# A change to a kernel

A Trainium2 kernel in Tile. Each change is traced through the code before it is run; then its result is given, and at the end why.

## The inputs

From the reference program:

~~~python
D_MODEL = 1024
BATCH = 1
SEQ = 2048
DEPTH = 1
DEC_BATCH = 8
DEC_SEQ = 1
PAST_LEN = 512
PAGE_SIZE = 128
D_MIX = D_MODEL
D_ATT = D_MIX // 2
D_CHK = D_MIX - D_ATT
HEAD_DIM = 64
N_HEADS = D_ATT // HEAD_DIM
CHUNK = 128
CH_GROUP = 128
N_GROUPS = D_CHK // CH_GROUP
Q_BLOCK = 128
EPS = 1e-6
SCALE = HEAD_DIM ** -0.5
SPLIT_IDX = (D_ATT, 2 * D_ATT, 3 * D_ATT, 3 * D_ATT + N_HEADS, 4 * D_ATT + N_HEADS,
             4 * D_ATT + N_HEADS + D_CHK, 4 * D_ATT + N_HEADS + 2 * D_CHK)
D_IN = 4 * D_ATT + N_HEADS + 3 * D_CHK
kernel_name = 'hymba_fox_chunk_gmlp_decode_step'
_drawn_inputs = setup_inputs
def setup_inputs(seed: int = 0) -> dict:
    key = jax.random.key(seed)
    ks = jax.random.split(key, 16)
    f32 = jnp.float32
    n_pages = PAST_LEN // PAGE_SIZE
    n_used = DEC_BATCH * n_pages
    n_phys = n_used + (n_used + 3) // 4
    nrm = jax.random.normal
    x_prompt = nrm(ks[0], (BATCH, SEQ, D_MODEL), f32)
    x_sample = nrm(ks[1], (DEC_BATCH, DEC_SEQ, D_MODEL), f32)
    cache_k = nrm(ks[2], (DEPTH, n_phys, PAGE_SIZE, N_HEADS, HEAD_DIM), f32)
    cache_v = nrm(ks[3], (DEPTH, n_phys, PAGE_SIZE, N_HEADS, HEAD_DIM), f32)
    cache_logf = jax.nn.log_sigmoid(3.0 + nrm(ks[4], (DEPTH, n_phys, PAGE_SIZE, N_HEADS), f32))
    page_table = jax.random.permutation(ks[5], n_phys)[:n_used].reshape(DEC_BATCH, n_pages).astype(jnp.int32)
    g_norm = 1.0 + 0.02 * nrm(ks[6], (DEPTH, D_MODEL), f32)
    w_in = nrm(ks[7], (DEPTH, D_MODEL, D_IN), f32) * D_MODEL ** -0.5
    b_f = 3.0 + 0.5 * nrm(ks[8], (DEPTH, N_HEADS), f32)
    g_q = 1.0 + 0.02 * nrm(ks[9], (DEPTH, HEAD_DIM), f32)
    g_k = 1.0 + 0.02 * nrm(ks[10], (DEPTH, HEAD_DIM), f32)
    g_v = 1.0 + 0.02 * nrm(ks[11], (DEPTH, D_CHK), f32)
    w_s = nrm(ks[12], (DEPTH, N_GROUPS, CHUNK, CHUNK), f32) * CHUNK ** -0.5
    b_s = 1.0 + 0.1 * nrm(ks[13], (DEPTH, N_GROUPS, CHUNK), f32)
    w_out = nrm(ks[14], (DEPTH, D_MIX, D_MODEL), f32) * D_MIX ** -0.5
    return {'x_prompt': x_prompt, 'x_sample': x_sample, 'cache_k': cache_k, 'cache_v': cache_v,
            'cache_logf': cache_logf, 'page_table': page_table, 'g_norm': g_norm, 'w_in': w_in,
            'b_f': b_f, 'g_q': g_q, 'g_k': g_k, 'g_v': g_v, 'w_s': w_s, 'b_s': b_s, 'w_out': w_out}
def setup_inputs(seed=0):
    import zlib
    import numpy as np
    out = dict(_drawn_inputs(seed))
    spreads = {}
    factors = {'cache_logf': 3.08, 'g_norm': 2.721, 'g_q': 25.047, 'g_v': 7.463}
    for name, (base, spread) in spreads.items():
        noise = np.random.default_rng([zlib.crc32(name.encode()), seed]).standard_normal(out[name].shape)
        drawn = base * np.exp(spread * noise) if base else spread * noise
        out[name] = __import__('jax').numpy.asarray(drawn.astype(out[name].dtype))
    for name, factor in factors.items():
        out[name] = (out[name] * factor).astype(out[name].dtype)
    return out
~~~

## The kernel

This version passes the check below. Parts that the changes do not touch are left out, as marked.

~~~python
from contextlib import ExitStack
from itertools import chain
import concourse.bass as bass
import concourse.tile as tile
from concourse import bass_utils, mybir
from concourse.masks import make_identity
from concourse._compat import with_exitstack
F32 = mybir.dt.float32
F32R = mybir.dt.float32r
BF16 = mybir.dt.bfloat16
I32 = mybir.dt.int32
AF = mybir.ActivationFunctionType
# ... lines 13 to 16 left out
P = 128
SEQ = 2048
D = 1024
KT = D // P
NT = SEQ // P
NH = 8
HD = 64
NG = 4
EPS = 1e-6
SCALE = HD ** -0.5
BIG = 1e30
DB = 8
NPG = 4
D_IN = 3592
# ... lines 31 to 53 stand in the diff
PAIRS = (14,)
KSTART = 8
PACE = 800.0
SSTART = 10000.0
NBET = 2
GLAG = 2500.0
RLAG = 2800.0
LAG2 = [0.0] * 14 + [1500.0, 6000.0]
TLAG = 1300.0
TLAG0 = 1300.0
ACLAG = 5000.0
@with_exitstack
def hymba_step(ctx, tc, x_prompt, x_sample, cache_k, cache_v, cache_logf, page_table, g_norm, w_in,
# ... lines 67 to 72 left out
    xs = x_sample.rearrange("b s d -> (b s) d")
    w = w_in[0]
    wo = w_out[0]
# ... lines 76 to 87 left out
    const = ctx.enter_context(tc.tile_pool(name="const", bufs=1))
    big = ctx.enter_context(tc.tile_pool(name="big", bufs=16))
    med = ctx.enter_context(tc.tile_pool(name="med", bufs=11))
    wk = ctx.enter_context(tc.tile_pool(name="wk", bufs=WK))
    sm = ctx.enter_context(tc.tile_pool(name="sm", bufs=12))
    dr = ctx.enter_context(tc.tile_pool(name="dr", bufs=1, space=DRAM))
    cnt = [0]
    def tname(t):
        cnt[0] += 1
        return f"{t}_{cnt[0]}"
    def s8(dt=F32, t="s8"):
        return big.tile([P, 2048], dt, tag="s8", name=tname(t))
    def s4(dt=F32, t="s4"):
        return med.tile([P, D], dt, tag="s4", name=tname(t))
    def raw2():
        return med.tile([P, 512], F32, tag="raw", bufs=3, name=tname("raw"))
    def s2(dt=F32, t="s2"):
        return wk.tile([P, 512], dt, tag="t2", name=tname(t))
    def small(n):
        return sm.tile([P, 8], F32, tag="sm", name=tname("sm"))[:, :n]
    pool_of = {}
    def bank(tag, n=512):
        pool, bufs = pool_of[tag]
        return pool.tile([P, n], F32, tag=tag, bufs=bufs, name=tname(tag))
    class Pe:
        clock = 0.0
        waiting = []
        given = 0
        decode, side, steps = 1e12, 1e12, None
    def pe(ns):
        Pe.clock += ns
    def later(ns, fn):
        Pe.given += 1
        Pe.waiting.append((Pe.clock + ns, Pe.given, fn))
        Pe.waiting.sort(key=lambda w_: w_[:2])
    def pump(all_=False):
        while Pe.waiting and (all_ or Pe.waiting[0][0] <= Pe.clock):
            Pe.waiting.pop(0)[2]()
        if not all_ and Pe.clock >= Pe.side:
            m = next(mgen)
            mdone[0] += m
# ... lines 129 to 134 stand in the diff
    def transpose(out, in_, idn):
        nc.tensor.transpose(out, in_, idn)
        pe(109)
    ctx.enter_context(tc.manual_schedule(engines={mybir.EngineType.PE}))
    zero1 = const.tile([P, 1], F32, name="zero1")
    nc.vector.memset(zero1, 0.0)
    nc.scalar.activation(sm.tile([P, 8], F32, tag="sm", name="junk0")[:, :1], zero1, AF.Square, bias=zero1)
    ident = const.tile([P, P], F32, name="ident")
    make_identity(nc, ident)
    identb = const.tile([P, P], BF16, name="identb")
    nc.vector.tensor_copy(identb, ident)
    maskf = s2(t="maskf")[:, :P]
# ... lines 147 to 151 left out
    maskg = s2(t="maskg")[:, :P]
# ... lines 153 to 159 left out
    gT = const.tile([P, KT], F32, name="gT")
# ... lines 161 to 163 left out
    gvT = const.tile([P, NG], F32, name="gvT")
    bsb = const.tile([P, NG, P], F32, name="bsb")
    w00 = const.tile([DB, NG], F32, name="w00")
    fz_all = const.tile([P, NT, NH], F32, name="fz_all")
    last = const.tile([NH, 4], F32, name="last")
    wst = s4(F32R, "wst").rearrange("s (g t) -> s g t", g=NG)
    hTs = const.tile([P, KT, 40], F32R, name="hTs")
# ... lines 171 to 174 left out
    mT = dr.tile([512, SEQ], F32, name="mT")
    zT = dr.tile([512, SEQ], F32, name="zT")
# ... lines 177 to 183 left out
    tiny = dr.tile([3, DB, NH], F32, name="tiny")
# ... lines 185 to 189 left out
    def split(hi, lo, src, eng):
        if eng == "act":
            nc.scalar.copy(hi, src)
        elif eng == "dve":
            nc.vector.tensor_copy(hi, src)
        else:
            nc.gpsimd.tensor_scalar(hi, src, 1.0, 0.0, op0=ALU.mult, op1=ALU.add)
        nc.vector.tensor_tensor(lo, src, hi.bitcast(F32), op=ALU.subtract)
# ... lines 198 to 202 left out
        nc.vector.scalar_tensor_tensor(lo, src, g, hi.bitcast(F32), op0=ALU.mult, op1=ALU.subtract)
# ... lines 204 to 224 left out
    def load_unit(segs, raws=None, between=None):
        n = sum(m for _, m in segs)
        out = []
        for k in range(KT):
            if k % 2 == 0:
                hi, lo = (s4(F32R, t)[:, :2 * n].rearrange("p (k f) -> p k f", k=2) for t in ("wh", "wl"))
            raw = (raws[k] if raws else raw2())[:, :n]
# ... lines 232 to 241 left out
    def norm_tile(xa, xv, rows=P):
# ... lines 243 to 258 left out
    def turn_tile(i, hv):
# ... lines 260 to 263 left out
        for b in range(2):
            hi, lo = hT[c][b]
            pt = bank("tp")
# ... lines 267 to 272 left out
    def turn_sample(hv):
        pt = bank("tp")
# ... lines 275 to 287 left out
    def tok_products(unit, n, i):
        t = slice((i % 4) * P, (i % 4 + 1) * P)
        po = bank("acc")
        for k in range(KT):
            wh, wl = unit[k]
            hi, lo = (a[:, k % 4, t] for a in hT[i // 4][k // 4])
# ... lines 294 to 312 left out
    def norm_factors(src, n, width, rows=P):
        sq = s2(t="sq")[:rows, :n * width]
        nc.scalar.activation(sq, src, AF.Square, bias=zero1[:rows])
        ss = small(n)[:rows]
        nc.vector.tensor_reduce(ss, sq.rearrange("p (n d) -> p n d", n=n), axis=AX.X, op=ALU.add)
        return rstd_of(ss, n, rows, 1.0 / width)
    def scaled(src, r, n, width, rows=P):
        o = s2(t="nrm")[:rows]
        ov = o[:, :n * width].rearrange("p (n d) -> p n d", n=n)
        nc.vector.tensor_tensor(ov, src.rearrange("p (n d) -> p n d", n=n),
                                r.unsqueeze(2).to_broadcast([rows, n, width]), op=ALU.mult)
        return o, ov
    def mul_g(ov, a, b, gap, width, rows=P):
        nc.vector.tensor_tensor(ov[:, a:b], ov[:, a:b], gap.unsqueeze(1).to_broadcast([rows, b - a, width]),
                                op=ALU.mult)
    def qkv_tile(u, unit, i):
        po = yield from tok_products(unit, 392 if u == 3 else 384, i)
        t0 = i * P
# ... lines 331 to 335 left out
        if m:
# ... lines 337 to 339 left out
            def scale():
# ... lines 341 to 347 left out
                def turn():
                    pt = bank("tp")
                    for j in range(m // 2):
                        transpose(pt[:, j * P:(j + 1) * P], o[:, j * P:(j + 1) * P], ident)
                    hi, lo = s2(F32R, "qkh")[:, :cols], s2(F32R, "qkl")[:, :cols]
                    split(hi, lo, pt[:, :cols], "act")
                    for src, dst in ((hi, qk_hi), (lo, qk_lo)):
                        nc.sync.dma_start(dst[f0:f0 + cols, t0:t0 + P].rearrange("(j p) t -> p j t", p=P),
                                          src.rearrange("p (j t) -> p j t", t=P).bitcast(F32))
# ... lines 357 to 368 left out
    def gv_tile(unit, i):
        po = yield from tok_products(unit, 512, i)
        r = norm_factors(po, NG, P)
        hi, lo = s2(F32R, "gvh"), s2(F32R, "gvl")
        def scale():
            o, _ = scaled(po, r, NG, P)
            split(hi, lo, o, "act")
        def mix():
            mx = s2(t="mx")
            mx3 = mx.rearrange("c (g t) -> c g t", g=NG)
            for b in range(2):
# ... lines 380 to 384 left out
                for g2 in range(2):
                    g = 2 * b + g2
                    nc.vector.scalar_tensor_tensor(mx3[:, g], pm[:, g2, :P], gvT[:, g:g + 1], bsb[:, g],
                                                   op0=ALU.mult, op1=ALU.add)
                    nc.vector.scalar_tensor_tensor(mx3[:, g], pm[:, g2, P:], gvT[:, g:g + 1], mx3[:, g],
                                                   op0=ALU.mult, op1=ALU.add)
            nc.sync.dma_start(mixT[:, i * P:(i + 1) * P].rearrange("(g c) t -> c g t", c=P), mx3)
        later(RLAG, scale)
        later(LAG + LAG2[i], mix)
    def feat_steps(po, unit, f0, cp):
        for k in range(KT):
            wh, wl = unit[k]
            a, b = wh[:, f0:f0 + P], wl[:, f0:f0 + P]
            hi, lo = (t[:, k % 4] for t in hT[cp][k // 4])
            mm(po, a, hi, k == 0, False, 216)
            mm(po, a, lo, False, False, 216)
            mm(po, b, hi, False, k == KT - 1, 216)
            yield 648
    def twice_silu(po):
        th, sz = s2(t="th"), s2(t="sz")
        nc.scalar.activation(th, po, AF.Tanh, bias=zero1, scale=0.5)
        nc.vector.scalar_tensor_tensor(sz, th, 1.0, po, op0=ALU.add, op1=ALU.mult)
# ... lines 407 to 409 left out
    def u_steps(unit, f0, f, cp, tag, mx):
        nc.sync.dma_start(mx, cols_of(mixT, f, cp))
        po = bank(tag)
        yield from feat_steps(po, unit, f0, cp)
        nc.vector.scalar_tensor_tensor(mx, mx, 0.5, po, op0=ALU.mult, op1=ALU.mult)
    def zc_steps(unit, f0, f, cp, tag, mx):
        po = bank(tag)
        yield from feat_steps(po, unit, f0, cp)
        sz = twice_silu(po)
        nc.gpsimd.tensor_tensor(mx, mx, sz, op=ALU.mult)
        nc.sync.dma_start(cols_of(mT, f, cp), mx)
    def za_steps(unit, f0, f, cp, tag):
        po = bank(tag)
        yield from feat_steps(po, unit, f0, cp)
        nc.sync.dma_start(cols_of(zT, f, cp), twice_silu(po))
    def gates():
        ones8 = s2(t="ones8")[:NH]
        nc.vector.memset(ones8, 1.0)
        for r in range(2, 4):
            for b in range(4):
                nc.sync.dma_start(kx[:, r, b * 512:(b + 1) * 512], ones8)
        lf = s2(t="lf")[:, :NT * NH]
        lf3 = lf.rearrange("p (n h) -> p n h", h=NH)
        steps = log_sigmoid(lf, fz_all.rearrange("p n h -> p (n h)"), P, NT * NH, lambda n: s2(t="lsig")[:, :n])
        def step():
            if next(steps, 1) is None:
                later(GLAG, step)
# ... lines 437 to 456 stand in the diff
    am_s = dr.tile([B, D], F32, name="am_s")
    z_s = dr.tile([B, 512], F32, name="z_s")
    o_s = dr.tile([B, NPG, NH * 576], F32, name="o_s")
    def silu2(z):
        th = s2(t="th")[:B]
        nc.scalar.activation(th, z, AF.Tanh, bias=zero1[:B], scale=0.5)
        nc.vector.scalar_tensor_tensor(th, th, 1.0, z, op0=ALU.add, op1=ALU.mult)
        return th
    def from_ps(o, n=512):
        t = s2(t="ps")[:B, :n]
# ... lines 467 to 487 stand in the diff
        for (gi, o) in ((0, OQ), (1, OK)):
            src = from_ps(o)
            yield 5000
            r = norm_factors(src, NH, HD, rows=B)
            yield 3000
            t, ov = scaled(src, r, NH, HD, rows=B)
            mul_g(ov, 0, NH, gqk[:B, gi], HD, rows=B)
            qk.append(t)
        qn, kn = qk
# ... lines 497 to 499 left out
        t = s2(t="qk")[:B]
        nc.vector.tensor_tensor(t, qn, kn, op=ALU.mult)
        sself = small(NH)[:B]
        nc.vector.tensor_reduce(sself, t.rearrange("p (n d) -> p n d", n=NH), axis=AX.X, op=ALU.add)
        fz2 = small(NH)[:B]
        nc.sync.dma_start(fz2, p_s[:, OF:OF + NH])
        yield 3000
        nc.sync.dma_start(tiny[1], sself)
        nc.vector.tensor_tensor(fz2, fz2, bfb[:B], op=ALU.add)
        lf2 = small(NH)[:B]
        for _ in log_sigmoid(lf2, fz2, B, NH, small):
# ... lines 511 to 513 left out
        nc.sync.dma_start(tiny[0], lf2)
    dmas = [None, None]
    def page_loads(b, gs, jobs):
        prev = dmas.pop(0)
        for g in gs:
            at = pt_sb[0:1, b * NPG + g:b * NPG + g + 1]
            with (tc.issue_after(prev.ins) if prev is not None else ExitStack()):
                reg = nc.sync.value_load(at, min_val=0, max_val=n_phys - 1)
            for src, dst in jobs:
                ins = nc.sync.dma_start(dst(g), src[bass.ds(reg, 1)].rearrange("o p f -> (o p) f"))
        dmas.append(ins)
    def gates_and_scores(t):
        return (t[:, i * NPG * BH:(i + 1) * NPG * BH].rearrange("p (n m) -> p n m", n=NPG) for i in range(2))
    def decode_scores():
        keep = s2(t="keep")
        lfp, sc = gates_and_scores(keep)
        for b in range(B):
            hs = slice(b * NH, (b + 1) * NH)
            qb = s2(t="qb")
            nc.sync.dma_start(qb, q_s[b].partition_broadcast(P))
            for g in range(NPG):
                kb = s2(t="kb")
                page_loads(b, (g,), [(ck, lambda g: kb), (clf, lambda g: lfp[:, g, hs])])
                nc.gpsimd.tensor_tensor(kb, kb, qb, op=ALU.mult)
                nc.vector.tensor_reduce(sc[:, g, hs], kb.rearrange("p (n d) -> p n d", n=NH), axis=AX.X, op=ALU.add)
                yield DEC[0]
        nc.sync.dma_start(kept, keep)
    def decode_attention():
        keep = s8(t="keep")
        nc.sync.dma_start(keep[:, :512], kept)
# ... lines 544 to 550 stand in the diff
        for g in range(NPG):
            transpose(pt[:BH, g * P:(g + 1) * P], lfp[:, g], ident)
        nc.scalar.copy(lfT, pt[:BH])
        nc.vector.tensor_tensor_scan(cc, one, lfT, 0.0, op0=ALU.mult, op1=ALU.add)
        pt = bank("tp")
        for g in range(NPG):
# ... lines 557 to 571 stand in the diff
        nc.vector.tensor_tensor(own[:, 7:8], own[:, 4:5], own[:, 6:7], op=ALU.mult)
        nc.sync.dma_start(tiny[2].rearrange("b (h o) -> (b h) o", o=1), own[:, 7:8])
        yield DEC[1]
        pt = bank("tp")
        for g in range(NPG):
            transpose(pt[:, g * BH:(g + 1) * BH], lg[:, g * P:(g + 1) * P], ident[:BH, :BH])
        nc.scalar.copy(prT[:, :, :BH], pt[:, :NPG * BH].rearrange("p (n m) -> p n m", n=NPG))
        for b in range(B):
            hs = slice(b * NH, (b + 1) * NH)
            vb = s8(t="vb").rearrange("p (g f) -> p g f", g=NPG)
            page_loads(b, range(NPG), [(cv, lambda g: vb[:, g])])
            def summed(b=b, vb=vb):
                po = bank("tp")
                for g in range(NPG):
                    mm(po[g * 32:(g + 1) * 32], prT[:, g, b * NH:b * NH + 32], vb[:, g], True, True, 216)
                t = s2(t="ob")
                nc.scalar.copy(t, po)
                for g in range(NPG):
                    nc.sync.dma_start(o_s[b, g, :NH * 512].rearrange("(n f) -> n f", n=NH), t[g * 32:g * 32 + NH])
            later(DEC[3], summed)
            yield DEC[2]
    def decode_out():
        am = s4(t="am")[:B]
        a2 = am[:, :512]
# ... lines 596 to 613 stand in the diff
        p3 = pt[:, :KT * B].rearrange("p (k t) -> p k t", k=KT)
# ... lines 615 to 622 stand in the diff
            for k in range(KT):
                wh, wl = wo_hl[k, f]
                mm(po[:40], amT[:, k], wh, k == 0, False, 216)
                mm(po[:40], amT[:, k], wl, False, k == KT - 1, 216)
            t = s2(t="so")[:B]
            nc.scalar.copy(t, po[32:32 + B])
            nc.vector.tensor_tensor(t, t, po[:B], op=ALU.add)
            xf = xys[:, f * 512:(f + 1) * 512]
            nc.vector.tensor_tensor(xf, t, xf, op=ALU.add)
# ... lines 632 to 650 stand in the diff
            units.append(nxt)
            if n + 1 < len(jobs):
                nxt = fill_weights(jobs[n + 1][0])
# ... lines 654 to 659 stand in the diff
                elif n % 3 == 1:
                    mxs[cp] = s2(t="mxu")
                    yield from u_steps(unit, 0, f, cp, "fl", mxs[cp])
# ... lines 663 to 668 stand in the diff
            yield 0
            yield from zc_steps(units[1], 0, f, cp, "fl", mx)
            if cp == 3:
                break
            yield 0
            while "k1" not in heads.get(NH - 1, {}):
                yield -1
            load_out_weights(0)
    def fillers():
        yield from filler()
        load_out_weights(1)
        yield from out_tiles()
    fgen = fillers()
    debt, hold = [0.0], [0.0]
    def fill(ns):
        debt[0] += ns
        while debt[0] > 0 and Pe.clock >= hold[0]:
            got = next(fgen, None)
            if got is None or got < 0:
                debt[0] = 0.0
                return
            if got == 0:
                hold[0] = Pe.clock + FGAP
            debt[0] -= got
    def load_keys(h):
        k2 = s8(F32R, "k2")
# ... lines 695 to 698 left out
    def load_values(hd):
        k1 = s8(F32R, "k1")
# ... lines 701 to 704 left out
        vst = s4(t="vst").rearrange("p (n e) -> p n e", e=HD)
        nc.sync.dma_start(vst, v_st[h])
        hd.update(k1=k1, vst=vst)
# ... lines 708 to 712 left out
    def load_queries(h, c):
        while (h, c) not in shifted:
            if next(mgen, None) is None:
                pump(all_=True)
        t = s4(F32R, "q2")
        a, cs = h * HD, slice(c * 512, (c + 1) * 512)
        nc.sync.dma_start(t[:HD, :512].bitcast(F32), qk_hi[a:a + HD, cs])
        nc.sync.dma_start(t[HD:, :512].bitcast(F32), qk_hi[a:a + HD, cs])
        nc.sync.dma_start(t[:HD, 512:].bitcast(F32), qk_lo[a:a + HD, cs])
        nc.sync.dma_start(t[HD:HD + 2, 512:].bitcast(F32), kx[h, 2:4, cs])
        nc.sync.dma_start(t[HD + 2:HD + 4, 512:].bitcast(F32), mrow[h, :, cs])
        return t
    def load_hi(h, c):
        t = s4(F32R, "q1")
        a, cs = h * HD, slice(c * 1024, (c + 1) * 1024)
        nc.sync.dma_start(t[:HD].bitcast(F32), qk_hi[a:a + HD, cs])
        nc.sync.dma_start(t[HD:HD + 2].bitcast(F32), kx[h, 2:4, cs])
        return t
    def maxima(hd):
        h = hd["h"]
        nxt = load_hi(h, 0)
        for c in range(2):
            q = nxt
            if c == 0:
                nxt = load_hi(h, 1)
            for i in range(8 * c, 8 * c + 8):
# ... lines 739 to 741 left out
                for n, (c0, m) in enumerate(cut):
                    sp = bank("tp")[:, :m]
# ... lines 744 to 753 left out
    def shifts(h, c, part):
        mx = sm.tile([P, 2, 4], F32R, tag="mx", bufs=2, name=tname("mx"))
        if c:
            m4 = small(4)
            nc.vector.tensor_reduce(m4, part, axis=AX.X, op=ALU.min)
        else:
            m4 = part[:, :, 0]
        nc.vector.tensor_scalar(mx[:, 0], m4, -1.0, None, op0=ALU.mult)
        nc.vector.scalar_tensor_tensor(mx[:, 1], m4, -1.0, mx[:, 0].bitcast(F32), op0=ALU.mult, op1=ALU.subtract)
        def turn():
            shifted.add((h, c))
            pt = bank("tp")
            transpose(pt[:8, :P], mx.rearrange("p r n -> p (r n)").bitcast(F32), ident)
            t = s2(t="mt")[:8, :P]
# ... lines 768 to 774 stand in the diff
            avq.pop(0)()
    due = {}
    nt = [0]
    qload = {}
    def flush(slot, fn=None):
        if slot in due and fn in (None, due[slot]):
            due.pop(slot)()
    def values(hd):
        h = hd["h"]
        for at, c in enumerate(QCS):
            q = qload.pop((h, c))
            acc = accs[at % 2]
            st = {}
            for kt in range(4 * c + 4):
                if kt == 4 * c + 4 - QLEAD:
# ... lines 790 to 792 left out
                n0 = max(0, kt - 4 * c) * P
                ns = max(512 - n0, 256) * 0.422
                sp = bank("sc")
                ks = slice(kt * P, (kt + 1) * P)
                mm(sp[:, n0:], hd["k1"][:, ks], q[:, n0:512], True, False, ns)
                if kt >= 4 * c:
                    mm(sp[:, n0:n0 + P], identb, maskb[:, 1], False, False, 56)
                mm(sp[:, n0:], hd["k2"][:HD + 4, ks], q[:HD + 4, 512 + n0:], False, True, ns)
                if kt == 0:
                    flush(at % 2)
# ... lines 803 to 818 stand in the diff
                    av, fin = st["av"], kt == 4 * c + 3
                    e = kt % 2
                    mm(av[e * HD:(e + 1) * HD, n0:], hd["vst"][:, kt], p[:, n0:], kt < 2, kt >= 4 * c + 2,
                       (512 - n0) * 0.844)
                    if fin:
                        t = s2(t="at")
                        nc.scalar.copy(t[:HD], av[HD:])
                        nc.vector.tensor_tensor(t[:HD], t[:HD], av[:HD], op=ALU.add)
                        nc.sync.dma_start(aT[h * HD:(h + 1) * HD, c * 512:(c + 1) * 512], t[:HD])
                        def add_up():
                            pt = bank("tp")
                            for j in range(4):
                                transpose(pt[:, j * P:(j + 1) * P], acc[:, j * P:(j + 1) * P], ident)
                            rs = small(4)
                            nc.vector.tensor_reduce(rs, pt.rearrange("p (j k) -> p j k", j=4), axis=AX.X, op=ALU.add)
                            nc.vector.reciprocal(rs, rs)
                            def done():
                                pt = bank("tp")
                                transpose(pt[:4, :P], rs, ident)
                                t = s2(t="rt")[:4, :P]
                                nc.scalar.copy(t, pt[:4, :P])
                                nc.sync.dma_start(rT[h, c * 512:(c + 1) * 512].rearrange("(n p) -> n p", p=P), t)
                                if h == NH - 1:
                                    finished[0] += 1
                                    for i in range(OFIRST if finished[0] == 1 else 0):
                                        prepare(i)
                            later(2000, done)
                        due[at % 2] = add_up
                        later(ACLAG, lambda: flush(at % 2, add_up))
                avq.append(step)
                if kt % AVB == AVB - 1 or kt == 4 * c + 3:
                    run_av(0)
                yield 2 * ns + (512 - n0) * 0.844
    MT = 17408 * 0.422
    VT = 17408 * 0.422 * 4
    heads = {}
    def all_maxima():
        for h in range(NH):
            yield from maxima(heads[h])
            if h + 1 < NH:
# ... lines 859 to 895 stand in the diff
            for n, k in enumerate(KORDER):
                wh, wl = wo_hl[k, f]
                mm(po, hi[:, k], wh, n == 0, False, 216)
                mm(po, hi[:, k], wl, False, False, 216)
                mm(po, lo[:, k], wh, False, n == KT - 1, 216)
                yield 648
            nc.vector.tensor_tensor(xy[:, fs], xy[:, fs], po, op=ALU.add)
            if i == NT - 1:
                nc.scalar.dma_start(y[i * P:(i + 1) * P, fs], xy[:, fs])
        if i < NT - 1:
            nc.scalar.dma_start(y[i * P:(i + 1) * P], xy)
    finished = [0]
    ins = {}
    def prepare(i):
        if i < NT and i not in ins and finished[0] > i // 4:
# ... lines 911 to 935 stand in the diff
            [(OGV, 512)], [(OU, 256), (OZC, 256)], [(OU + 256, 256), (OZC + 256, 256)], [(OZA, 512)]]
    WID = [sum(m for _, m in s) for s in SEGS]
    order = [3, 0, 1, 2, 4, 5, 6, 7]
    with ExitStack() as p1:
        psa = p1.enter_context(tc.tile_pool(name="psa", bufs=2, space=PSUM, reuse_waits="tile"))
        pool_of.update(acc=(psa, 4), tp=(psa, 2), pm=(psa, 2))
        normd = {0: norm_prompt(0)}
        raws = [s8(t="wraw") for _ in range(2)]
        units = {order[0]: load_unit(SEGS[order[0]], [raws[k // 4][:, (k % 4) * 512:(k % 4 + 1) * 512]
                                                      for k in range(KT)],
                                     lambda: turn_tile(0, normd.pop(0)))}
        normd[1] = norm_prompt(1)
        nc.sync.dma_start(pt_sb, page_table.rearrange("b n -> (b n)").unsqueeze(0))
        nc.sync.dma_start(gqk[:, 0], g_q[0].partition_broadcast(P))
        nc.sync.dma_start(gqk[:, 1], g_k[0].partition_broadcast(P))
        nc.vector.tensor_scalar(gqk[:, 0], gqk[:, 0], -SCALE, None, op0=ALU.mult)
        nc.sync.dma_start(bfb, b_f[0].partition_broadcast(P))
        nc.sync.dma_start(gvT, g_v[0].rearrange("(g c) -> c g", g=NG), allow_slow_non_contiguous=True)
# ... lines 954 to 956 left out
        wsr = s2(t="wsr")
        wsr3 = wsr.rearrange("t (g s) -> t g s", g=NG)
        nc.gpsimd.dma_start(wsr3, w_s[0].rearrange("g t s -> t g s"))
        nc.gpsimd.affine_select(wsr3, wsr3, pattern=[[0, NG], [-1, P]], compare_op=ALU.is_ge, fill=0.0,
                                base=0, channel_multiplier=1)
        def mix_weights():
            wsp = bank("tp")
            for g in range(NG):
                transpose(wsp[:, g * P:(g + 1) * P], wsr[:, g * P:(g + 1) * P], ident)
            wsp3 = wsp.rearrange("s (g t) -> s g t", g=NG)
            split(wst[:, :, :P], wst[:, :, P:], wsp3, "act")
        for pos, u in enumerate(order):
            unit = units.pop(u)
            nxt = order[pos + 1] if pos + 1 < len(order) else None
            group = []
            if u <= 4:
                for i in range(NT):
                    if pos == 0:
                        if i + 2 < NT:
                            normd[i + 2] = norm_prompt(i + 2)
                        if i + 1 == NT - 1:
                            pump(all_=True)
                            turn_tile(i + 1, normd.pop(i + 1))
                        elif i + 1 < NT - 1:
                            later(TLAG if i else TLAG0, lambda i=i: turn_tile(i + 1, normd.pop(i + 1)))
                        if i == 2:
                            mix_weights()
                            sample = norm_tile(xs, s4(t="xt")[:DB], DB)
                            later(20000, lambda: turn_sample(sample))
                    group.append(qkv_tile(u, unit, i) if u <= 3 else gv_tile(unit, i))
                    if i == NT - 2:
                        group.insert(0, sample_products(unit, WID[u], SEGS[u]))
                    if u == 4 and i == KSTART:
                        Pe.decode, Pe.steps = Pe.clock, chain(decode_qk(), decode_scores())
# ... lines 991 to 993 left out
                    if i == (NT - 2 if pos == 0 else 7):
                        units[nxt] = load_unit(SEGS[nxt])
                if u == 3:
                    gates()
            else:
                for cp in range(NCP):
                    for f in range(2):
                        if u < 7:
                            mx = s2(t="mxu")
                            of = 2 * (u - 5) + f
                            group = [u_steps(unit, f * P, of, cp, "acc", mx),
                                     zc_steps(unit, 256 + f * P, of, cp, "acc", mx)]
                        else:
                            group = [za_steps(unit, g * P, g, cp, "acc") for g in (2 * f, 2 * f + 1)]
                        if cp == NCP - 1 and f == 1:
                            group.insert(0, sample_products(unit, WID[u], SEGS[u]))
                        together(*group)
# ... lines 1011 to 1016 stand in the diff
        for _ in Pe.steps:
            pass
        pump(all_=True)
    psb = ctx.enter_context(tc.tile_pool(name="psb", bufs=1, space=PSUM, reuse_waits="tile"))
    pool_of.update(sc=(psb, NSC), tp=(psb, NTP), av=(psb, NAV), fl=(psb, 1))
    ring = []
# ... lines 1023 to 1028 stand in the diff
        mdone[0] += c
        fill(c * PRE)
        pump()
    qload[0, QCS[0]] = load_queries(0, QCS[0])
    for h in range(NH):
# ... lines 1034 to 1043 stand in the diff
            pump()
            while mdone[0] / MT < min(h + vdone / VT + AHEAD, NH):
                m = next(mgen, None)
                if m is None:
                    mdone[0] = NH * MT
                    break
                mdone[0] += m
                fill(m * (FILL if h < NH - 1 else FILL7))
                pump()
    run_av(0)
    pump(all_=True)
    hold[0] = 0.0
    last_phase[0] = True
    for _ in fgen:
# ... lines 1058 to 1063 left out
def kernel(**inputs):
# ... lines 1065 to 1067 left out
    from concourse import mybir as _mybir
    from concourse.bass_utils import run_bass_kernel_spmd as _run
    nc = _bacc.Bacc("TRN2", target_bir_lowering=False, num_devices=1)
    arrays, args = {}, []
    for name in _INS:
        a = _np.ascontiguousarray(inputs[name])
        arrays[f"in_{name}_dram"] = a
        args.append(nc.dram_tensor(f"in_{name}_dram", a.shape, _mybir.dt.from_np(a.dtype), kind="ExternalInput").ap())
    for i, (shape, dtype) in enumerate(_OUTS):
        dt = _mybir.dt.from_np(_np.dtype(dtype))
        args.append(nc.dram_tensor(f"out_{i}_dram", shape, dt, kind="ExternalOutput").ap())
# ... lines 1079 to 1082 left out
~~~

## The check

Each version is built for the chip and then run in the instruction-level simulator with its race detector on. The run must end, and the outputs must be finite and agree with the reference within bounds. A version can fail by a data race, a semaphore race, a deadlock, NaN or inf, wrong values, a read of memory that it has not written, or a refusal by the build. The simulator fills memory that was never written with NaN and refuses most reads of bytes that still belong to an earlier tile. Tile gives a tile its slot at its first write; tiles of one tag take their slots in the order in which the code first writes them, while other ready work may be reordered; a deadlock over slots is found when the kernel is built. The race detector takes semaphore waits and drains, with what follows from them, as order. Queue order serves between TensorE's matmuls and transposes, except in the row-tile case below; on another engine it does not order a compute instruction's write after an earlier compute instruction's read, whatever the distance. It also counts as data races, when nothing orders them, two engines on one PSUM bank and 32-partition quadrant, reads included; two matmuls from different row tiles of one tiling mode into one bank and quadrant; and two Pool instructions in which different Q7 cores both read or both write the same 16 partitions, the cores being counted from each operand's start partition. A wait on an engine's compute instruction covers its earlier compute instructions. Most reads of SBUF or PSUM bytes last written under another tensor's name are refused, padding included.

## Change 1, to the kernel above

~~~diff
--- before.py
+++ after.py
@@ -31,23 +31,28 @@
 OQ, OK, OV, OF = 0, 512, 1024, 1536
 OZA, OU, OGV, OZC = 1544, 2056, 2568, 3080
 NCP = 2
-FILL = 0.41
-FILL7 = 0.42
+FILL = 0.47
+FILL7 = 0.95
+FLAG = 7000.0
+WOLAG = 8000.0
+WOSTEP = 2500.0
+OLAG = 11000.0
+SLAG = 3000.0
 LAG = 6400.0
 AVB = 8
-WK = 10
+WK = 11
 FGAP = 1500.0
 NSC = 2
 NTP = 3
 NAV = 2
 QCS = (0, 1, 2, 3)
-DSUM = 4
 AHEAD = 0.6
 QLEAD = 3
 PRE = 1.2
 DEC = (3300, 15000, 26000, 14000)
-DSTART = 2
-OAHEAD = 2
+DSTART = 1
+DGATE = 6000.0
+OAHEAD = 3
 KORDER = (4, 5, 6, 7, 0, 1, 2, 3)
 WOENG = ('act',)
 OFIRST = 1
@@ -129,6 +134,9 @@
             Pe.side = Pe.clock + PACE if mdone[0] < AHEAD * MT else 1e12
         if not all_ and Pe.clock >= Pe.decode:
             Pe.decode = Pe.clock + (next(Pe.steps, None) or 1e12)
+    def until(ready):
+        while not ready():
+            Pe.waiting.pop(0)[2]()
     def mm(out, lhsT, rhs, start, stop, ns):
         nc.tensor.matmul(out, lhsT, rhs, start=start, stop=stop)
         pe(ns)
@@ -437,20 +445,23 @@
             else:
                 nc.sync.dma_start(lf_out.rearrange("(n p) h -> p n h", p=P), lf3, allow_slow_non_contiguous=True)
                 later(3000, turn)
-        def turn():
-            for b in range(4):
-                pt = bank("tp")
-                for j in range(4):
-                    transpose(pt[:NH, j * P:(j + 1) * P], lf3[:, 4 * b + j], ident)
-                lT, cs = s2(t="lT")[:NH], s2(t="cs")[:NH]
-                nc.scalar.copy(lT, pt[:NH])
-                nc.vector.tensor_tensor_scan(cs, ones8, lT, 0.0 if b == 0 else last[:, b - 1:b],
-                                             op0=ALU.mult, op1=ALU.add)
-                nc.vector.tensor_copy(last[:, b:b + 1], cs[:, 511:512])
+        def turn(b=0):
+            pt = bank("tp")
+            for j in range(4):
+                transpose(pt[:NH, j * P:(j + 1) * P], lf3[:, 4 * b + j], ident)
+            lT, cs = s2(t="lT")[:NH], s2(t="cs")[:NH]
+            nc.scalar.copy(lT, pt[:NH])
+            nc.vector.tensor_tensor_scan(cs, ones8, lT, 0.0 if b == 0 else last[:, b - 1:b],
+                                         op0=ALU.mult, op1=ALU.add)
+            nc.vector.tensor_copy(last[:, b:b + 1], cs[:, 511:512])
+            def parts():
                 ch, cl = s2(F32R, "ch")[:NH], s2(F32R, "cl")[:NH]
                 split(ch, cl, cs, "act")
                 for r, t in enumerate((ch, cl)):
                     nc.sync.dma_start(kx[:, r, b * 512:(b + 1) * 512], t.bitcast(F32))
+                if b < 3:
+                    turn(b + 1)
+            later(GLAG, parts)
         later(GLAG, step)
     B = DB
     BH = DB * NH
@@ -467,21 +478,28 @@
         nc.sync.dma_start(t, p_s[:, o:o + n])
         return t
     def decode_gate():
+        gvb = s2(t="gvb")[:B]
         gvp = from_ps(OGV)
-        gvn, _ = scaled(gvp, norm_factors(gvp, NG, P, rows=B), NG, P, rows=B)
-        gvb = s2(t="gvb")[:B]
         nc.sync.dma_start(gvb, g_v[0].partition_broadcast(B))
+        yield DGATE
+        r = norm_factors(gvp, NG, P, rows=B)
+        yield DGATE
+        gvn, _ = scaled(gvp, r, NG, P, rows=B)
         nc.vector.tensor_tensor(gvn, gvn, gvb, op=ALU.mult)
         nc.sync.dma_start(gvs_out, gvn)
+        u_, zc_ = from_ps(OU), from_ps(OZC)
         m2 = s2(t="m2")[:B]
         m3 = m2.rearrange("p (g c) -> p g c", g=NG)
         nc.vector.tensor_tensor(m3, gvn.rearrange("p (g c) -> p g c", g=NG),
                                 w00.unsqueeze(2).to_broadcast([B, NG, P]), op=ALU.mult)
         nc.vector.tensor_tensor(m3, m3, bsb[:B, :, 0:1].to_broadcast([B, NG, P]), op=ALU.add)
-        nc.vector.scalar_tensor_tensor(m2, m2, 0.5, from_ps(OU), op0=ALU.mult, op1=ALU.mult)
-        nc.vector.tensor_tensor(m2, m2, silu2(from_ps(OZC)), op=ALU.mult)
+        yield DGATE
+        nc.vector.scalar_tensor_tensor(m2, m2, 0.5, u_, op0=ALU.mult, op1=ALU.mult)
+        nc.vector.tensor_tensor(m2, m2, silu2(zc_), op=ALU.mult)
         nc.sync.dma_start(am_s[:, 512:], m2)
-        nc.sync.dma_start(z_s, silu2(from_ps(OZA)))
+        za_ = from_ps(OZA)
+        yield DGATE
+        nc.sync.dma_start(z_s, silu2(za_))
     def decode_qk():
         nc.sync.dma_start(vs_out, p_s[:, OV:OV + 512])
         qk = []
@@ -544,7 +562,10 @@
         lfp, sc = gates_and_scores(keep)
         prT = keep[:, 512:896].rearrange("p (n m) -> p n m", n=NPG)
         nc.vector.memset(prT[:, :, BH:], 0.0)
-        yield 5000
+        own = small(8)[:BH]
+        nc.sync.dma_start(own[:, 0:1], tiny[0].rearrange("b (h o) -> (b h) o", o=1))
+        nc.sync.dma_start(own[:, 1:2], tiny[1].rearrange("b (h o) -> (b h) o", o=1))
+        yield 8000
         one, lfT, cc = (s2(t=t)[:BH] for t in ("one", "lfT", "cc"))
         nc.vector.memset(one, 1.0)
         pt = bank("tp")
@@ -557,15 +578,14 @@
             transpose(pt[:BH, g * P:(g + 1) * P], sc[:, g], ident)
         lg = s2(t="lg")[:BH]
         nc.vector.tensor_tensor(lg, cc, pt[:BH], op=ALU.add)
-        own = small(8)[:BH]
-        nc.sync.dma_start(own[:, 0:1], tiny[0].rearrange("b (h o) -> (b h) o", o=1))
-        nc.sync.dma_start(own[:, 1:2], tiny[1].rearrange("b (h o) -> (b h) o", o=1))
         nc.vector.tensor_tensor(own[:, 0:1], own[:, 0:1], own[:, 1:2], op=ALU.add)
         nc.vector.tensor_tensor(own[:, 0:1], own[:, 0:1], cc[:, 511:512], op=ALU.add)
         nc.vector.tensor_reduce(own[:, 2:3], lg, axis=AX.X, op=ALU.min)
         nc.vector.tensor_tensor(own[:, 2:3], own[:, 2:3], own[:, 0:1], op=ALU.min)
+        yield DGATE
         nc.scalar.activation(lg, lg, AF.Exp, bias=own[:, 2:3], scale=-1.0, accum_out=own[:, 3:4])
         nc.scalar.activation(own[:, 4:5], own[:, 0:1], AF.Exp, bias=own[:, 2:3], scale=-1.0)
+        yield DGATE
         nc.vector.tensor_tensor(own[:, 5:6], own[:, 3:4], own[:, 4:5], op=ALU.add)
         nc.vector.reciprocal(own[:, 6:7], own[:, 5:6])
         nc.vector.tensor_scalar(lg, lg, own[:, 6:7], None, op0=ALU.mult)
@@ -596,18 +616,22 @@
         nc.sync.dma_start(am[:, 512:], am_s[:, 512:])
         prs = small(NH)[:B]
         nc.sync.dma_start(prs, tiny[2])
-        nc.vector.tensor_tensor(a2.rearrange("p (n d) -> p n d", n=NH),
-                                from_ps(OV).rearrange("p (n d) -> p n d", n=NH),
-                                prs.unsqueeze(2).to_broadcast([B, NH, HD]), op=ALU.mult)
+        v_ = from_ps(OV)
         o4, ob, zb = s8(t="o4")[:B], s2(t="ob")[:B], s2(t="zb")[:B]
         nc.sync.dma_start(o4.rearrange("b (g n d) -> b g n d", g=NPG, n=NH),
                           o_s.rearrange("b g (n x) -> b g n x", n=NH)[:, :, :, :HD])
+        nc.sync.dma_start(zb, z_s)
+        xys = s4(t="xys")[:B]
+        nc.sync.dma_start(xys, xs)
+        yield
+        nc.vector.tensor_tensor(a2.rearrange("p (n d) -> p n d", n=NH), v_.rearrange("p (n d) -> p n d", n=NH),
+                                prs.unsqueeze(2).to_broadcast([B, NH, HD]), op=ALU.mult)
         nc.vector.tensor_reduce(ob, o4.rearrange("b (g f) -> b f g", g=NPG), axis=AX.X, op=ALU.add)
-        nc.sync.dma_start(zb, z_s)
         nc.vector.tensor_tensor(a2, a2, ob, op=ALU.add)
         nc.vector.scalar_tensor_tensor(a2, a2, 0.5, zb, op0=ALU.mult, op1=ALU.mult)
-        return am
-    def out_sample(am):
+        yield
+        yield from out_sample(am, xys)
+    def out_sample(am, xys):
         pt = bank("tp")
         for k in range(KT):
             transpose(pt[:, k * B:(k + 1) * B], am[:, k * P:(k + 1) * P], ident[:B, :B])
@@ -615,8 +639,6 @@
         amT = s2(F32R, "amTs")[:, :KT * 40].rearrange("p (k t) -> p k t", k=KT)
         nc.vector.memset(amT.bitcast(F32), 0.0)
         split(amT[:, :, 0:B], amT[:, :, 32:32 + B], p3, "act")
-        xys = s4(t="xys")[:B]
-        nc.sync.dma_start(xys, xs)
         yield
         for f in range(2):
             po = bank("sc")
@@ -632,19 +654,24 @@
         nc.sync.dma_start(ys, xys)
     def fill_weights(o):
         hi, lo = (s4(F32R, t).rearrange("p (k f) -> p k f", k=KT) for t in ("fh", "fl"))
-        for half in range(2):
-            raw = raw2().rearrange("p (k f) -> p k f", k=4)
-            nc.sync.dma_start(raw, w[half * 512:(half + 1) * 512, o:o + P].rearrange("(k p) f -> p k f", p=P))
+        got = []
+        def halves(half, raw):
             for k in range(4):
                 kk = 4 * half + k
                 nc.gpsimd.tensor_scalar(raw[:, k], raw[:, k], gT[:, kk:kk + 1], 0.0, op0=ALU.mult, op1=ALU.add)
             sl = slice(4 * half, 4 * half + 4)
             nc.gpsimd.tensor_scalar(hi[:, sl], raw, 1.0, 0.0, op0=ALU.mult, op1=ALU.add)
             nc.gpsimd.tensor_tensor(lo[:, sl], raw, hi[:, sl].bitcast(F32), op=ALU.subtract)
-        return [(hi[:, k], lo[:, k]) for k in range(KT)]
+            got.extend((hi[:, k], lo[:, k]) for k in range(4 * half, 4 * half + 4))
+        for half in range(2):
+            raw = raw2().rearrange("p (k f) -> p k f", k=4)
+            nc.sync.dma_start(raw, w[half * 512:(half + 1) * 512, o:o + P].rearrange("(k p) f -> p k f", p=P))
+            later(FLAG * (1 + half), lambda half=half, raw=raw: halves(half, raw))
+        return got
+    first = []
     def filler():
         jobs = [(o + f * P, f) for f in range(4) for o in (OZA, OU, OZC)] if NCP < 4 else []
-        nxt = fill_weights(jobs[0][0]) if jobs else None
+        nxt = first.pop()
         mxs = {}
         units = []
         for n, (o, f) in enumerate(jobs):
@@ -654,6 +681,7 @@
             if n + 2 >= len(jobs):
                 continue
             unit = units.pop()
+            until(lambda: len(unit) == KT)
             for cp in range(NCP, 4):
                 if n % 3 == 0:
                     yield from za_steps(unit, 0, f, cp, "fl")
@@ -663,6 +691,7 @@
                 else:
                     yield from zc_steps(unit, 0, f, cp, "fl", mxs.pop(cp))
                 yield 0
+        until(lambda: len(units[0]) == len(units[1]) == KT)
         for cp in range(NCP, 4):
             mx = s2(t="mxu")
             yield from u_steps(units[0], 0, f, cp, "fl", mx)
@@ -768,7 +797,7 @@
             nc.scalar.copy(t, pt[:8, :P])
             for r in range(2):
                 nc.sync.dma_start(mrow[h, r, c * 512:(c + 1) * 512].rearrange("(n p) -> n p", p=P), t[4 * r:4 * r + 4])
-        later(1500, turn)
+        later(SLAG, turn)
     avq = []
     def run_av(keep):
         while len(avq) > keep:
@@ -803,16 +832,21 @@
                 p = ring[nt[0] % len(ring)]
                 nt[0] += 1
                 nc.scalar.activation(p[:, n0:], sp[:, n0:], AF.Exp, bias=zero1, scale=-1.0)
-                if kt == 0:
+                if kt == 0 or kt == 2 and c:
                     p0 = p
                 elif kt == 1:
                     if n0:
                         nc.gpsimd.memset(p[:, :n0], 0.0)
                         n0 = 0
                     nc.gpsimd.tensor_tensor(acc, p0, p, op=ALU.add)
+                elif kt == 3 and c:
+                    nc.vector.tensor_tensor(accd, p0, p, op=ALU.add)
+                elif kt % 4 == 3 and kt < 4 * c:
+                    nc.vector.tensor_tensor(accd, accd, p, op=ALU.add)
                 else:
-                    eng = nc.vector if kt % DSUM == DSUM - 1 else nc.gpsimd
-                    eng.tensor_tensor(acc[:, n0:], acc[:, n0:], p[:, n0:], op=ALU.add)
+                    nc.gpsimd.tensor_tensor(acc[:, n0:], acc[:, n0:], p[:, n0:], op=ALU.add)
+                    if kt == 4 * c + 1:
+                        nc.gpsimd.tensor_tensor(acc, acc, accd, op=ALU.add)
                 def step(kt=kt, p=p, n0=n0, acc=acc, c=c, st=st, at=at):
                     if kt == 0:
                         st["av"] = bank("av")
@@ -859,37 +893,46 @@
                 load_values(heads[h + 1])
     wo_hl = {}
     def load_out_weights(f):
-        for n, k in enumerate(KORDER):
+        tiles = []
+        def load(n, k):
             if n % 2 == 0:
-                t = s8(F32R, "wo")
+                tiles.append(s8(F32R, "wo"))
+            t = tiles[-1]
             hi, lo = (t[:, (2 * (n % 2) + r) * 512:(2 * (n % 2) + r + 1) * 512] for r in range(2))
             raw = raw2()
             nc.sync.dma_start(raw, wo[k * P:(k + 1) * P, f * 512:(f + 1) * 512])
-            split(hi, lo, raw, WOENG[n % len(WOENG)])
-            wo_hl[k, f] = hi, lo
+            def parts():
+                split(hi, lo, raw, WOENG[n % len(WOENG)])
+                wo_hl[k, f] = hi, lo
+            later(WOLAG, parts)
+        for n, k in enumerate(KORDER):
+            later(n * WOSTEP, lambda n=n, k=k: load(n, k))
     def rows_of(t, t0):
         return t[:, t0:t0 + P].rearrange("(k p) t -> p k t", p=P)
     def out_inputs(i):
         t0 = i * P
-        az = s4(t="az")
+        az, xy = s4(t="az"), s4(t="xy")
         a4, z4 = (az[:, b * 512:(b + 1) * 512].rearrange("p (k t) -> p k t", k=4) for b in range(2))
         m4, r4 = (s2(t=t).rearrange("p (k t) -> p k t", k=4) for t in ("m4", "r4"))
+        nc.sync.dma_start(m4, rows_of(mT, t0))
+        nc.sync.dma_start(z4, rows_of(zT, t0))
         nc.sync.dma_start(a4, rows_of(aT, t0))
-        nc.sync.dma_start(z4, rows_of(zT, t0))
-        nc.sync.dma_start(m4, rows_of(mT, t0))
         rv = rT[:, t0:t0 + P].rearrange("(k o) t -> o k t", o=2)
         for o in range(2):
             nc.sync.dma_start(r4[o * HD:(o + 1) * HD], rv[o].partition_broadcast(HD))
-        nc.gpsimd.tensor_tensor(z4, z4, r4, op=ALU.mult)
-        nc.vector.scalar_tensor_tensor(a4, a4, 0.5, z4, op0=ALU.mult, op1=ALU.mult)
-        am = s8(F32R, "am")
-        hi, lo = (am[:, r * D:(r + 1) * D].rearrange("p (k t) -> p k t", k=KT) for r in range(2))
-        split(hi[:, 4:], lo[:, 4:], m4, "act")
-        split(hi[:, :4], lo[:, :4], a4, "act")
-        return hi, lo
-    def out_products(i, hi, lo, tags):
-        xy = s4(t="xy")
-        nc.sync.dma_start(xy, x[i * P:(i + 1) * P])
+        nc.sync.dma_start(xy, x[t0:t0 + P])
+        got = {}
+        def parts():
+            nc.gpsimd.tensor_tensor(z4, z4, r4, op=ALU.mult)
+            am = s8(F32R, "am")
+            hi, lo = (am[:, r * D:(r + 1) * D].rearrange("p (k t) -> p k t", k=KT) for r in range(2))
+            split(hi[:, 4:], lo[:, 4:], m4, "act")
+            nc.vector.scalar_tensor_tensor(a4, a4, 0.5, z4, op0=ALU.mult, op1=ALU.mult)
+            split(hi[:, :4], lo[:, :4], a4, "act")
+            got.update(hi=hi, lo=lo, xy=xy)
+        later(OLAG, parts)
+        return got
+    def out_products(i, hi, lo, xy, tags):
         for f in range(2):
             fs = slice(f * 512, (f + 1) * 512)
             po = bank(tags[f])
@@ -911,25 +954,24 @@
             ins[i] = out_inputs(i)
     last_phase = [False]
     def out_tiles():
-        am = gs = None
+        gs = None
         for i in range(NT):
-            prepare(i)
-            while i not in ins :
-                yield -1
+            while i not in ins or not ins[i] or len(wo_hl) < 2 * KT:
                 prepare(i)
+                if last_phase[0]:
+                    Pe.waiting.pop(0)[2]()
+                else:
+                    yield -1
             for n in range(1, OAHEAD + 1):
                 prepare(i + n)
-            if i == 9:
+            if i == 8:
                 for _ in Pe.steps:
                     pass
                 pump(all_=True)
-                am = decode_out()
-            if i == 10:
-                gs = out_sample(am)
-                next(gs)
-            yield from out_products(i, *ins.pop(i), ("sc", "av") if last_phase[0] else ("fl", "fl"))
-            if i == 10:
+                gs = decode_out()
+            if gs is not None and i < 12:
                 next(gs, None)
+            yield from out_products(i, **ins.pop(i), tags=("sc", "av") if last_phase[0] else ("fl", "fl"))
     mgen = all_maxima()
     mdone = [0.0]
     SEGS = [[(0, 384)], [(384, 384)], [(768, 384)], [(1152, 392)],
@@ -1011,6 +1053,7 @@
                     if u == 7 and cp == 0:
                         heads[0] = load_keys(0)
                         load_values(heads[0])
+                        first.append(fill_weights(OZA))
                         Pe.side = Pe.clock + SSTART
                     if cp == 0 and nxt is not None:
                         units[nxt] = load_unit(SEGS[nxt])
@@ -1023,6 +1066,7 @@
     for t in [s8(t="p"), s8(t="p"), s4(t="p")]:
         ring += [t[:, a:a + 512] for a in range(0, t.shape[1], 512)]
     accs = [s2(t="acc") for _ in range(2)]
+    accd = s2(t="accd")
     Pe.side = 1e12
     while mdone[0] < AHEAD * MT:
         c = next(mgen)
@@ -1034,10 +1078,8 @@
         if h + 1 < NH:
             heads[h + 1] = load_keys(h + 1)
         vdone = 0.0
-        if h == DSTART - 1:
-            decode_gate()
         if h == DSTART:
-            Pe.decode, Pe.steps = Pe.clock, decode_attention()
+            Pe.decode, Pe.steps = Pe.clock, chain(decode_gate(), decode_attention())
         for c in values(heads[h]):
             vdone += c
             fill(c * (FILL if h < NH - 1 else FILL7))
~~~

### Trace

1. Hunks in diff order.
- Constants: pacing values, `WK` 10→11 (tag t2, +2 KiB per partition), `DSTART` 1, `OAHEAD` 3, `DSUM` removed.
- `until`: pops `Pe.waiting` until a condition holds.
- `gates.turn`: one block per call; `ch`/`cl` (t2) and the `kx` stores deferred into `parts`.
- `decode_gate`: becomes a generator; t2 tiles `gvb, gvp, u_, zc_, m2, za_` live across yields.
- `decode_attention`: `own` (tag sm, 12 slots) and its `tiny` loads move to the top; two more yields.
- `decode_out`/`out_sample`: generator; `xys` (s4), `v_`, `o4`, `zb` loaded early.
- `fill_weights`: `hi`/`lo` (s4) written in deferred `halves`; raw tag (3 slots) held; `first` list.
- `filler`: `first.pop()`, two `until` calls.
- `shifts`: lag only.
- `values`: second accumulator `accd` (t2).
- `load_out_weights`: loads and splits deferred (s8, raw).
- `out_inputs`/`out_products`: `xy` (s4) loaded early; `am` (s8) deferred.
- `out_tiles`: new wait loop; `decode_out` stepped at i=8..11.
- `first.append(fill_weights(OZA))` at u=7, cp=0; `accd` allocated; `decode_gate` chained at h=1.

2. `accd`, by hand. c=0: kt=0 sets `p0`; kt=1 writes `acc = p0 + p`; kt=2,3 take the else branch, and `kt == 4*c+1` means kt=1, which never reaches it, so `accd` is not read. c=1: kt=2 sets `p0`, kt=3 writes `accd = p0 + p`, n0=0 for both. kt=4 adds to `acc`; kt=5 adds to `acc[:, 128:]`, then `acc += accd`. kt=7 fails `kt < 4` and goes to `acc`. c=3: `accd` takes 2,3,7,11, folded at kt=13; kt=15 goes to `acc`. Every kt is counted once, and kt=3 overwrites `accd` before each fold. The ring has 4+4+2=10 entries, so `p0` survives one step. The precedence is `kt == 0 or (kt == 2 and c)`, as the trace assumed.

3. `gates.turn` against `kx` readers. Is `kx[:, 0:2]` complete before the keys are loaded? Four blocks take 4×2500 of clock plus the log-sigmoid steps, started after order position 0 (u=3). The key loads come at u=7, seven units later, each unit being tens of thousands of clock (16 tiles × 8 × three matmuls in the units up to u=4). `last[:, b-1:b]` is written in `turn(b-1)` before `turn(b)` is traced. `ones8` stays live in t2 about 10000 longer, and `WK` grows by one.

4. `first` and `halves`. `first.append` sits under `u == 7 and cp == 0`. `Pe.side` is set there once in the passing code; its indentation lies at the level of `for f`, so it runs once. `nxt` is None for u=7, so no `load_unit` competes for raw. The two raws hold 2 of 3 slots; `halves` fire at +7000 and +14000, or at the `pump(all_=True)` that ends the first phase. `filler` pops it at the first `fill`. `got` fills half 0 then half 1 by sort order, so index k matches.

5. Raw tag in `filler`. At job n, `fill_weights(n+1)` traces two raw loads; then `until(len(unit)==KT)` concerns job n. Were job n's halves still pending, the fourth raw load would need the slot released by job n's half 0, traced later on Pool, behind a sync-queue DMA. Job n's halves were posted one job earlier. One job costs 2 cp × 8 × 648 = 10368 of its own clock, and fill runs at 0.47 of attention clock, so about 10368/0.47 ≈ 22000 more passes: above 14000. At the tail: n=10 posts job 11 and continues; n=11 continues at once. At n=10 the pending raws are job 10's (posted at n=9, one full job earlier, done), so only two are live. `until` then forces job 11's halves.

6. Can `until` run on an empty list? Whenever `len(unit) < 8` a `halves` entry is in `Pe.waiting`. `until` pops other callbacks early, all in time order. `flush(at%2, add_up)` reads `acc`, already fully traced when posted, because the `step` that posts it, the one of `kt == 4*c + 3`, runs after all kt of the chunk. Callbacks use bank "tp" or none, and no "fl" bank is open at the call.

7. `load_out_weights`. Loads every 2500, split 8000 later: at load n=3 (7500) three raws are unsplit, so the fourth needs the slot freed by the split at 8000 on ACT and DVE. The load blocks the sync queue only if scheduled there before the slot is free; only PE is manually scheduled and other ready work may be reordered. The split of raw 0 depends on its own DMA and on an s8 slot `wo`. f=0 and f=1 use separate `tiles` lists. When f=1 overlaps f=0 the raws queue further, each freed by a split that needs no later raw. s8 first writes follow trace order: 8 `wo` tiles, 2 ring, `k1`/`k2`, `vb`/`keep`, `am`, `o4`, beside those that `hT` still holds for the filler, against 16. The `wo` count is unchanged, and `am` is now written later.

8. `out_tiles` loop. Before the last phase it yields -1, which `fill` handles. In the last phase `pump(all_=True)` has already run, all chunks are finished, so `prepare(i)` posts `parts`, and the pop has an entry. If `load_out_weights(1)` is called only then, its loads are in the list. `len(wo_hl)` reaches 16 as f=0 is called in `filler`; its repeated call per cp matches the earlier structure, and with cp=2,3 and the break at cp=3 it runs once. Keys `hi, lo, xy` match the signature.

9. s4 pressure (11 slots). Up to four tiles are prepared: `xy` ×4, `az` until its `parts`, plus decode `am`, `xys` from i=8: 4+4+2=10 at worst, plus the ring s4 tile, which is released after attention. During h=7: ring, `vst`, two `q2`, and up to 4 `xy` + 4 `az` = 12 when a chunk finishes. `az` is freed by `parts`, which needs an s8 slot and no later PE work beyond earlier products; a later `q2` waits for that. With `finished` gating, `prepare` reaches only i//4 < finished. This is tight but no printed cycle closes.

10. Decode. `decode_gate` holds `gvb, gvp`, then `u_, zc_, m2`: about three t2 across yields, beside 2 `acc`, `accd`, 2 `mxu`: 8 of 11, leaving three for transients. `own` holds one sm slot longer; `tiny[0..1]` were written in the first phase (`for _ in Pe.steps`). `decode_out` has three yields, so four `next` calls at i=8..11 finish it, including the `ys` store. `o_s` is complete after the pump at i=8. In `out_sample`, `pt` is consumed before its yield.

11. Weighing. No certain fault appears. The remaining risk is a slot deadlock in t2 or s4, then SBUF space from `WK` +2 KiB, whose total cannot be formed as lines are left out. The riskiest new access is the read of `accd` at `kt == 4 * c + 1`, closed by `elif kt == 3 and c` writing it first. A pass is forecast.

Verdict before the run: it passes the check (chance of passing: 66 in 100).

### Result

The version deadlocked.

~~~text
DeadlockException: Deadlock detected!
Tile q1_991_5978 (needed by I-5979, InstDMACopy from kernel.py::757) is waiting for a slot of tag 's4' of pool 'med' (bufs=11); all of that tag's slots are held by fh_985_5916, fl_986_5917, vst_984_5914, wh_930_5463, wh_934_5473, wh_938_5483, wh_942_5493, wl_931_5464, wl_935_5474, wl_939_5484, wl_943_5494.
Tile raw_1128_6562 (needed by I-6563, InstDMACopy from kernel.py::668) is waiting for a slot of tag 'raw' of pool 'med' (bufs=3); all of that tag's slots are held by raw_1037_6166, raw_1038_6168, raw_1127_6560.
If the tiles on a line above must be live at the same time, raise bufs= for their tag or give some of them another tag.
  line 1121, in kernel: with _tile.TileContext(nc, schedule_with_timeline_sim=True) as tc:
~~~

## Trying a fix

On the message's first line, all 11 s4 slots are held: eight wh/wl tiles (unit 7's weights by their count and the point reached), `vst_984`, `fh_985` and `fl_986`. `q1_991` is `load_hi`'s tile. Before the change the same point held nine, leaving two for `maxima`. The added `first.append(fill_weights(OZA))` at `u == 7 and cp == 0` posts `halves` 7000 ahead, before `Pe.side` at 10000, so fh and fl take both. The score matmuls reading q1 stand in the manual PE order ahead of unit 7's last products, which alone free wh/wl; the filler reads fh and fl later still. The second line, raw tag, likely follows: 1037, 1038 await `halves` whose fh/fl queue behind q1. A repair must write the first fill pair after unit 7's products; moving the call keeps the deferral everywhere.

~~~diff
--- before.py
+++ after.py
@@ -1054,5 +1054,4 @@
                         heads[0] = load_keys(0)
                         load_values(heads[0])
-                        first.append(fill_weights(OZA))
                         Pe.side = Pe.clock + SSTART
                     if cp == 0 and nxt is not None:
@@ -1060,4 +1059,5 @@
         for _ in Pe.steps:
             pass
+        first.append(fill_weights(OZA))
         pump(all_=True)
     psb = ctx.enter_context(tc.tile_pool(name="psb", bufs=1, space=PSUM, reuse_waits="tile"))
~~~

In unit 7 the s4 count returns to 8 + 1 + 2 = 11. The moved call's `halves` are traced by `pump(all_=True)`, after the last products of unit 7, so fh and fl wait only for earlier PE work, and `first.pop()` finds a full list. Raw slots of the first job are then released without anything later. The remaining risk is a later deadlock that this one hid: t2 with `m4`, `r4`, both `acc` and `accd`, or s4 with four `xy` and `az`. Chance of passing: 76 in 100.

The patched version passed the check.

The run confirms that the patched version builds and passes, though not on a chip. The patch cures the fault and gives up the early placement in unit 7. Two phrases need correcting. "A repair must write the first fill pair after unit 7's products": the message itself offers a higher `bufs=` or another tag, which would also break the wait if SBUF has the room. "keeps the deferral everywhere": `pump(all_=True)` directly follows, so the first pair's 7000 and 14000 lags are cut short. The PE order was partly a guess at left-out lines.

## Why change 1 failed

A slot comes free only after its tile's last reader, and `manual_schedule` fixes where that reader stands on PE, so a tile that PE reads ahead of the holders' last readers must fit in `bufs=11` beside them. Before the change the first `fill_weights` ran inside `filler`, after unit 7, when its eight weight tiles had no readers left. The old peak in unit 7 was already 11 of 11; the patch restores it, with no spare slot.

On a chip. The build stops while the instructions are being ordered, so no program exists and nothing reaches a chip.

The trace in hindsight. Step 4 visited the faulty line and tested one tag only: "`nxt` is None for u=7, so no `load_unit` competes for raw". It did not count `s4`, although step 1 had noted "`hi`/`lo` (s4)".

Step 9 counted `s4` for the output tiles and "During h=7", but not at `u == 7`. The printed `if k % 2 == 0:` with `for t in ("wh", "wl")` gives 8 tiles, `vst` one, and `maxima` calls `load_hi` twice: 11 before the change, 13 after. `Pe.side = Pe.clock + SSTART`, directly under the new line, shows the overlap.

Step 9 also left `fh`/`fl` and `q1` out of its h=7 count, and left 12 against 11 unresolved. That code, and the `raw` queues of steps 5 and 7, stand in the patched version, which passes, so they caused no deadlock there. Step 11 named an `s4` deadlock as a risk, but had only step 9's counts behind it, and its "No certain fault appears" was false.

To carry over. When a change moves a prefetch into an earlier phase, count the tiles of every tag it writes that are live at the new place, including tiles that side work will request before the holders' last readers in the fixed PE order, and compare the total with `bufs`.
